# Weight streaming for the layer-1 feed-forward around the second-half cross-attention residual

A Trainium2 kernel in Tile, reviewed for correctness before it was run.

## The reference

~~~python
import jax, jax.numpy as jnp
from jax import lax
import numpy as np
D_MODEL = 1024
BATCH = 1
SEQ = 1024
DEPTH = 2
MEM_LEN = 256
N_EVEN = (DEPTH + 1) // 2
N_ODD = DEPTH // 2
EPS = 1e-6
A_HEADS = 4
A_WIDTH = D_MODEL // 2
HEAD_DIM = A_WIDTH // A_HEADS
IDX_HEADS = 16
IDX_DIM = 64
TOPK_MAX = 256
Q_BLOCK = 128
ROPE_THETA = 500000.0
POOL_WINDOWS = (2, 4, 8, 16)
B_WIDTH = D_MODEL - A_WIDTH
POOL_GROUP = B_WIDTH // len(POOL_WINDOWS)
AB_SIZES = (A_WIDTH, A_WIDTH, A_WIDTH, B_WIDTH, IDX_HEADS * IDX_DIM, IDX_HEADS, IDX_DIM)
IN_AB = sum(AB_SIZES)
AB_SPLITS = [int(s) for s in np.cumsum(AB_SIZES)[:-1]]
D_CONV = D_MODEL
CONV_WIDTH = 31
C_HEADS = 4
C_HEAD_DIM = D_MODEL // C_HEADS
D_FF = -(-8 * D_MODEL // (3 * 256)) * 256
kernel_name = 'hybrid_dsa_pool_conformer_trunk'
def rmsnorm(x, g):
    xf = x.astype(jnp.float32)
    y = xf * lax.rsqrt(jnp.mean(xf * xf, axis=-1, keepdims=True) + EPS)
    return (y * g.astype(jnp.float32)).astype(x.dtype)
def layernorm(x, g, b):
    xf = x.astype(jnp.float32)
    mu = jnp.mean(xf, axis=-1, keepdims=True)
    var = jnp.mean(jnp.square(xf - mu), axis=-1, keepdims=True)
    y = (xf - mu) * lax.rsqrt(var + EPS)
    return (y * g.astype(jnp.float32) + b.astype(jnp.float32)).astype(x.dtype)
def rope_partial(x, pos):
    d = x.shape[-1]
    rot = d // 4
    half = rot // 2
    inv = ROPE_THETA ** (-jnp.arange(half, dtype=jnp.float32) * 2.0 / rot)
    ang = pos.astype(jnp.float32)[:, None] * inv[None, :]
    cos = jnp.cos(ang)[:, None, :]
    sin = jnp.sin(ang)[:, None, :]
    xf = x.astype(jnp.float32)
    x1, x2, rest = xf[..., :half], xf[..., half:rot], xf[..., rot:]
    out = jnp.concatenate([x1 * cos - x2 * sin, x2 * cos + x1 * sin, rest], axis=-1)
    return out.astype(x.dtype)
def dsa_attention(q, k, v, iq, iw, ik):
    bsz, t_len = q.shape[0], q.shape[1]
    topk = min(TOPK_MAX, t_len // 4)
    n_blocks = t_len // Q_BLOCK
    key_pos = jnp.arange(t_len)
    bidx = jnp.arange(bsz)[:, None, None]
    scale = HEAD_DIM ** -0.5
    def block(i):
        start = i * Q_BLOCK
        qb = lax.dynamic_slice_in_dim(q, start, Q_BLOCK, axis=1)
        iqb = lax.dynamic_slice_in_dim(iq, start, Q_BLOCK, axis=1)
        iwb = lax.dynamic_slice_in_dim(iw, start, Q_BLOCK, axis=1)
        qpos = start + jnp.arange(Q_BLOCK)
        s = jnp.einsum('bqhd,bsd->bqhs', iqb, ik).astype(jnp.float32)
        scores = jnp.einsum('bqhs,bqh->bqs', jax.nn.relu(s), iwb.astype(jnp.float32))
        causal = key_pos[None, :] <= qpos[:, None]
        scores = jnp.where(causal[None], scores, -jnp.inf)
        _, idx = lax.top_k(scores, topk)
        valid = idx <= qpos[None, :, None]
        ks = k[bidx, idx]
        vs = v[bidx, idx]
        logits = jnp.einsum('bqhd,bqkhd->bhqk', qb, ks).astype(jnp.float32) * scale
        logits = jnp.where(valid[:, None], logits, -jnp.inf)
        p = jax.nn.softmax(logits, axis=-1).astype(v.dtype)
        return jnp.einsum('bhqk,bqkhd->bqhd', p, vs)
    out = lax.map(block, jnp.arange(n_blocks))
    return jnp.transpose(out, (1, 0, 2, 3, 4)).reshape(q.shape)
def multiscale_pool(u, pool_w):
    t_len = u.shape[1]
    uf = u.astype(jnp.float32)
    cs = jnp.cumsum(uf, axis=1)
    t = jnp.arange(t_len)
    outs = []
    for g, w in enumerate(POOL_WINDOWS):
        sl = slice(g * POOL_GROUP, (g + 1) * POOL_GROUP)
        c = cs[..., sl]
        shifted = jnp.pad(c, ((0, 0), (w, 0), (0, 0)))[:, :t_len]
        cnt = jnp.minimum(t + 1, w).astype(jnp.float32)[None, :, None]
        outs.append((c - shifted) / cnt - uf[..., sl])
    pooled = jnp.stack(outs, axis=2).astype(u.dtype)
    y = jnp.einsum('btgc,gcd->btgd', pooled, pool_w)
    return y.reshape(u.shape)
def mixer_ab(xn, w_in, q_gain, k_gain, pool_w, pool_scale, w_out):
    bsz, t_len, _ = xn.shape
    proj = xn @ w_in
    q, k, v, u, iq, iw, ik = jnp.split(proj, AB_SPLITS, axis=-1)
    pos = jnp.arange(t_len)
    q = rope_partial(rmsnorm(q.reshape(bsz, t_len, A_HEADS, HEAD_DIM), q_gain), pos)
    k = rope_partial(rmsnorm(k.reshape(bsz, t_len, A_HEADS, HEAD_DIM), k_gain), pos)
    v = v.reshape(bsz, t_len, A_HEADS, HEAD_DIM)
    iq = rope_partial(iq.reshape(bsz, t_len, IDX_HEADS, IDX_DIM), pos)
    ik = rope_partial(ik.reshape(bsz, t_len, 1, IDX_DIM), pos)[:, :, 0]
    iw = iw * (IDX_HEADS ** -0.5 * IDX_DIM ** -0.5)
    a = dsa_attention(q, k, v, iq, iw, ik).reshape(bsz, t_len, A_WIDTH)
    b = multiscale_pool(u, pool_w) * pool_scale
    return jnp.concatenate([a, b], axis=-1) @ w_out
def conv_module(xn, w_in, b_in, dw_w, dw_b, ln_g, ln_b, w_out):
    h = xn @ w_in + b_in
    a, gate = jnp.split(h, 2, axis=-1)
    h = a * jax.nn.sigmoid(gate)
    h = lax.conv_general_dilated(
        h, dw_w[:, None, :], window_strides=(1,), padding=[(CONV_WIDTH - 1, 0)],
        dimension_numbers=('NWC', 'WIO', 'NWC'), feature_group_count=D_CONV) + dw_b
    h = jax.nn.silu(layernorm(h, ln_g, ln_b))
    return h @ w_out
def cross_attn(hn, memn, wq, wk, wv, q_gain, k_gain, wo):
    bsz, t_len, _ = hn.shape
    m_len = memn.shape[1]
    q = rmsnorm((hn @ wq).reshape(bsz, t_len, C_HEADS, C_HEAD_DIM), q_gain)
    k = rmsnorm((memn @ wk).reshape(bsz, m_len, C_HEADS, C_HEAD_DIM), k_gain)
    v = (memn @ wv).reshape(bsz, m_len, C_HEADS, C_HEAD_DIM)
    logits = jnp.einsum('bthd,bmhd->bhtm', q, k).astype(jnp.float32) * C_HEAD_DIM ** -0.5
    p = jax.nn.softmax(logits, axis=-1).astype(v.dtype)
    o = jnp.einsum('bhtm,bmhd->bthd', p, v).reshape(bsz, t_len, D_MODEL)
    return o @ wo
def swiglu(xn, w_gate, w_up, w_down):
    return (jax.nn.silu(xn @ w_gate) * (xn @ w_up)) @ w_down
def setup_inputs(seed: int = 0) -> dict:
    key = jax.random.key(seed)
    ks = iter(jax.random.split(key, 40))
    def dense(shape, fan_in):
        return jax.random.normal(next(ks), shape, jnp.float32) * fan_in ** -0.5
    def gain(shape):
        return 1.0 + 0.05 * jax.random.normal(next(ks), shape, jnp.float32)
    def bias(shape):
        return 0.02 * jax.random.normal(next(ks), shape, jnp.float32)
    return {
        'x': jax.random.normal(next(ks), (BATCH, SEQ, D_MODEL), jnp.float32),
        'mem': jax.random.normal(next(ks), (BATCH, MEM_LEN, D_MODEL), jnp.float32),
        'norm_mix': gain((DEPTH, D_MODEL)),
        'norm_cross': gain((DEPTH, D_MODEL)),
        'norm_mem': gain((DEPTH, D_MODEL)),
        'norm_ffn': gain((DEPTH, D_MODEL)),
        'w_in_ab': dense((N_EVEN, D_MODEL, IN_AB), D_MODEL),
        'a_q_norm': gain((N_EVEN, HEAD_DIM)),
        'a_k_norm': gain((N_EVEN, HEAD_DIM)),
        'pool_w': dense((N_EVEN, len(POOL_WINDOWS), POOL_GROUP, POOL_GROUP), POOL_GROUP),
        'pool_scale': gain((N_EVEN, B_WIDTH)),
        'w_out_ab': dense((N_EVEN, D_MODEL, D_MODEL), D_MODEL),
        'conv_w_in': dense((N_ODD, D_MODEL, 2 * D_CONV), D_MODEL),
        'conv_b_in': bias((N_ODD, 2 * D_CONV)),
        'conv_dw_w': dense((N_ODD, CONV_WIDTH, D_CONV), CONV_WIDTH),
        'conv_dw_b': bias((N_ODD, D_CONV)),
        'conv_ln_g': gain((N_ODD, D_CONV)),
        'conv_ln_b': bias((N_ODD, D_CONV)),
        'conv_w_out': dense((N_ODD, D_CONV, D_MODEL), D_CONV),
        'cross_wq': dense((DEPTH, D_MODEL, D_MODEL), D_MODEL),
        'cross_wk': dense((DEPTH, D_MODEL, D_MODEL), D_MODEL),
        'cross_wv': dense((DEPTH, D_MODEL, D_MODEL), D_MODEL),
        'cross_q_norm': gain((DEPTH, C_HEAD_DIM)),
        'cross_k_norm': gain((DEPTH, C_HEAD_DIM)),
        'cross_wo': dense((DEPTH, D_MODEL, D_MODEL), D_MODEL),
        'ffn_w_gate': dense((DEPTH, D_MODEL, D_FF), D_MODEL),
        'ffn_w_up': dense((DEPTH, D_MODEL, D_FF), D_MODEL),
        'ffn_w_down': dense((DEPTH, D_FF, D_MODEL), D_FF),
    }
def reference(x, mem, norm_mix, norm_cross, norm_mem, norm_ffn, w_in_ab, a_q_norm, a_k_norm,
              pool_w, pool_scale, w_out_ab, conv_w_in, conv_b_in, conv_dw_w, conv_dw_b,
              conv_ln_g, conv_ln_b, conv_w_out, cross_wq, cross_wk, cross_wv, cross_q_norm,
              cross_k_norm, cross_wo, ffn_w_gate, ffn_w_up, ffn_w_down):
    h = x
    for l in range(DEPTH):
        xn = rmsnorm(h, norm_mix[l])
        if l % 2 == 0:
            e = l // 2
            h = h + mixer_ab(xn, w_in_ab[e], a_q_norm[e], a_k_norm[e], pool_w[e],
                             pool_scale[e], w_out_ab[e])
        else:
            o = l // 2
            h = h + conv_module(xn, conv_w_in[o], conv_b_in[o], conv_dw_w[o], conv_dw_b[o],
                                conv_ln_g[o], conv_ln_b[o], conv_w_out[o])
        h = h + cross_attn(rmsnorm(h, norm_cross[l]), rmsnorm(mem, norm_mem[l]),
                           cross_wq[l], cross_wk[l], cross_wv[l], cross_q_norm[l],
                           cross_k_norm[l], cross_wo[l])
        h = h + swiglu(rmsnorm(h, norm_ffn[l]), ffn_w_gate[l], ffn_w_up[l], ffn_w_down[l])
    return h
_drawn_inputs = setup_inputs
def setup_inputs(seed=0):
    import zlib
    import numpy as np
    out = dict(_drawn_inputs(seed))
    spreads = {}
    factors = {'norm_cross': 8.0,
     'norm_mem': 5.986,
     'a_q_norm': 8.0,
     'a_k_norm': 8.0,
     'conv_b_in': 5.572,
     'conv_dw_b': 3.254,
     'conv_ln_b': 6.386,
     'cross_q_norm': 8.0,
     'cross_k_norm': 8.0}
    for name, (base, spread) in spreads.items():
        noise = np.random.default_rng([zlib.crc32(name.encode()), seed]).standard_normal(out[name].shape)
        drawn = base * np.exp(spread * noise) if base else spread * noise
        out[name] = __import__('jax').numpy.asarray(drawn.astype(out[name].dtype))
    for name, factor in factors.items():
        out[name] = (out[name] * factor).astype(out[name].dtype)
    return out
~~~

## The kernel before

This version deadlocked:

~~~text
DeadlockException: Deadlock detected!
Tile w_2557_16314 (needed by I-16315, InstActivation from kernel.py::76) is waiting for a slot of tag 'w' of pool 'common' (bufs=4); all of that tag's slots are held by w_2484_15953, w_2487_15985, w_2549_16248, w_2551_16253.
Tile raw_2565_16379 (needed by I-16380, InstDMACopy from kernel.py::87) is waiting for a slot of tag 'raw' of pool 'common' (bufs=2); all of that tag's slots are held by raw_2556_16312, raw_2558_16317.
If the tiles on a line above must be live at the same time, raise bufs= for their tag or give some of them another tag.
  line 1028, in kernel: nc = build(arrays)
  line 1022, in build: with tile.TileContext(nc, schedule_with_timeline_sim=True) as tc:
~~~

Parts that the change does not touch are left out, as marked.

~~~python
import math
from contextlib import ExitStack, contextmanager
import numpy as np
import concourse.bass as bass
import concourse.tile as tile
from concourse import mybir
from concourse.masks import make_identity
from concourse._compat import with_exitstack
F32 = mybir.dt.float32
F32R = mybir.dt.float32r
U32 = mybir.dt.uint32
I32 = mybir.dt.int32
AF = mybir.ActivationFunctionType
ALU = mybir.AluOpType
AX = mybir.AxisListType
P = 128
T = 1024
D = 1024
NK = D // P
HALF = 512
EPS = 1e-6
TOPK = 256
FILL = -3.4028234663852886e38
NEG = -1.0e37
NF = 22
MEM = 256
TAPS = 31
WINDOWS = (2, 4, 8, 16)
V_MIX, V_CROSS, V_MEM, V_FFN = 0, 16, 32, 48
V_AQ, V_AK, V_PS = 64, 65, 66
V_CB, V_DW, V_DB, V_LG, V_LB = 70, 86, 86 + 248, 342, 350
V_CQ, V_CK = 358, 362
NV = 366
@with_exitstack
def trunk_kernel(ctx: ExitStack, tc: tile.TileContext, io, dbg=None):
    nc = tc.nc
    uid = [0]
    def nm(s):
        uid[0] += 1
        return f"{s}_{uid[0]}"
    def pool(stack, name, **kw):
        return stack.enter_context(tc.tile_pool(name=name, bufs=1, reuse_waits="tile", **kw))
    PSUM = bass.MemoryType.PSUM
    cpool = ctx.enter_context(tc.tile_pool(name="const", bufs=1))
    com = pool(ctx, "common")
    dpool = ctx.enter_context(tc.tile_pool(name="spill", bufs=1, space=bass.MemoryType.DRAM))
    ps = pool(ctx, "ps", space=PSUM)
    def A(shape=(P, 1024), dt=F32, name="a"):
        return com.tile(list(shape), dt, tag="A", bufs=24, name=nm(name))
    def H(tag, shape=(P, 512), dt=F32):
        return com.tile(list(shape), dt, tag=tag, bufs={"sq": 3, "acc": 2, "xt": 3}[tag], name=nm(tag))
    def tiny(n=4, dt=F32, name="t"):
        return cpool.tile([P, 8], dt, tag="tiny", bufs=32, name=nm(name))[:, :n]
    def G(shape=(P, 512), name="g"):
        return ps.tile(list(shape), F32, tag="G", bufs=3, name=nm(name))
    def B(shape=(P, 512), name="b"):
        return ps.tile(list(shape), F32, tag="B", bufs=1, name=nm(name))
    def tap(name, ap):
        if dbg is not None and name in dbg:
            nc.sync.dma_start(dbg[name], ap)
    vecs = cpool.tile([P, NV], F32, name="vecs")
    nc.sync.dma_start(vecs, io["vecs"])
    ident = cpool.tile([P, P], F32, name="ident")
    make_identity(nc, ident)
    ones = cpool.tile([P, 1], F32, name="ones")
    nc.vector.memset(ones, 1.0)
    neghalf = cpool.tile([P, 8], F32, name="neghalf")
    nc.vector.memset(neghalf, -0.5)
    def vcol(c):
        return vecs[:, c:c + 1]
    def hs(half):
        return slice(half * HALF, (half + 1) * HALF)
    def tk(t):
        return slice(t * P, (t + 1) * P)
    def split(hi, lo, src, lo_eng=None):
        nc.scalar.activation(hi, src, AF.Copy)
        (lo_eng or nc.vector).tensor_tensor(lo, src, hi.bitcast(F32), op=ALU.subtract)
    class Stream:
        def __init__(self, alloc, ahead):
            self.src, self.alloc, self.ahead, self.made, self.at = [], alloc, ahead, [], 0
        def add(self, src, shape=(NK, P), eng=None):
            self.src.append((src, shape, eng))
        def _make(self):
            src, shape, eng = self.src[len(self.made)]
            n = shape[0] * shape[1]
            raw = com.tile([P] + list(shape), F32, tag="raw", bufs=2, name=nm("raw"))
            nc.sync.dma_start(raw, src)
            w = self.alloc(n)
            hi, lo = (w[:, i].rearrange("p (a b) -> p a b", b=shape[1]) for i in range(2))
            split(hi, lo, raw, eng)
            self.made.append((hi, lo))
        def prefetch(self, n):
            while len(self.made) < min(len(self.src), self.at + n):
                self._make()
        def next(self):
            self.prefetch(1 + self.ahead)
            w = self.made[self.at]
            self.made[self.at] = None
            self.at += 1
            return w
    W = Stream(lambda n: com.tile([P, 2, n], F32R, tag="w", bufs=4, name=nm("w")), 2)
    PL = nc.gpsimd
    def add_kv(l, eng):
        for m in range(NK):
            W.add(io["wk"][l, m], eng=eng)
        for n in range(2):
            for kp in range(4):
                W.add(io["wv"][l, n, kp], (2, HALF), eng)
    add_kv(0, PL)
    W.add(io["w_ikw"], (NK, 80), PL)
    for m in range(8):
        W.add(io["w0"][m], eng=PL)
    for m in (19, 18, 17, 16, 8, 9, 10, 11, 12, 13, 14, 15):
        W.add(io["w0"][m], eng=PL)
    for kp in range(4):
        W.add(io["w0v"][kp], (2, HALF), PL)
    add_kv(1, None)
    def add_ffn(l, chunks):
        for f in chunks:
            W.add(io["w_gate"][l, f])
            W.add(io["w_up"][l, f])
    def add_each(w):
        for m in range(w.shape[0]):
            W.add(w[m])
    def add_cross(l):
        for w in ("wq", "wq", "wo", "wo"):
            add_each(io[w][l])
    TAIL = [(f, f + 1) for f in range(18, NF, 2)]
    add_each(io["w_out"])
    add_cross(0)
    add_ffn(0, range(NF))
    add_ffn(0, TAIL[0])
    C1, C2, C3 = CC = 5, 6, 5
    add_each(io["conv_in"][:2 * C1])
    add_ffn(0, range(TAIL[1][0], NF))
    add_each(io["conv_in"][2 * C1:])
    add_each(io["conv_in"][:2 * C3])
    add_each(io["conv_out"])
    add_each(io["conv_in"][2 * C3:])
    add_each(io["wq"][1])
    add_each(io["wo"][1])
    add_each(io["conv_out"])
    add_each(io["wq"][1])
    add_ffn(1, range(2))
    add_each(io["wo"][1])
    add_ffn(1, range(2, NF))
    def mm3(out, lhs, rhs, first, last):
        (lh, ll), (rh, rl) = lhs, rhs
        nc.tensor.matmul(out, lh, rh, start=first, stop=False)
        nc.tensor.matmul(out, lh, rl, start=False, stop=False)
        nc.tensor.matmul(out, ll, rh, start=False, stop=last)
    def gemm_tile(out, w, xs, half, order=range(NK), cut=slice(None)):
        hi, lo = w
        for n, k in enumerate(order):
            xh, xl = xs(k, half)
            mm3(out, (hi[:, k], lo[:, k]), (xh[:, cut], xl[:, cut]), n == 0, n == NK - 1)
    def rstd_of(ss, n, inv, post=None):
        ms, rs = tiny(n, name="ms"), tiny(n, name="rs")
        nc.vector.tensor_scalar(ms, ss, inv, EPS, op0=ALU.mult, op1=ALU.add)
        nc.gpsimd.tensor_tensor(rs, ms, neghalf[:, :n], op=ALU.pow)
        if post is not None:
            nc.vector.tensor_scalar_mul(rs, rs, post)
        return rs
    def token_sums(out, src, n):
        for t in range(n // P):
            nc.tensor.matmul(out[:, t:t + 1], src[:, tk(t)], ones, start=True, stop=True)
    def broadcast(out, rs, cols):
        for i, c in enumerate(cols):
            nc.tensor.matmul(out[:, tk(i)], rs[:, c:c + 1].to_broadcast([P, P]), ident, start=True, stop=True)
    def sum_squares(src, n):
        acc = H("acc")
        for k in range(NK):
            d = acc if k == 0 else H("sq")
            nc.scalar.activation(d[:, :n], src(k), AF.Square)
            if k:
                nc.vector.tensor_tensor(acc[:, :n], acc[:, :n], d[:, :n], op=ALU.add)
        return acc
    def rms(src, n, gcol, dst):
        acc = sum_squares(src, n)
        nt = n // P
        st = B(name="st")
        token_sums(st, acc, n)
        rs = rstd_of(st[:, :nt], nt, 1.0 / D)
        bc = B(name="bc")
        broadcast(bc, rs, range(nt))
        for k in range(NK):
            t = H("xt")
            nc.vector.scalar_tensor_tensor(t[:, :n], src(k), vcol(gcol + k), bc[:, :n], op0=ALU.mult, op1=ALU.mult)
            hi, lo = dst(k)
            split(hi, lo, t[:, :n])
    def pairs(name):
        made = {}
        def get(k, half):
            if (k, half) not in made:
                made[k, half] = A((P, 2, HALF), F32R, name)
            t = made[k, half]
            return t[:, 0], t[:, 1]
        return get
    def normer(h, gcol, name):
        xn = pairs(name)
        return xn, lambda half: rms(lambda k: h(k, half), HALF, gcol, lambda k: xn(k, half))
    def ordered(tile_of, after=None):
        ws = {}
        for lo in (0, 4):
            for half in range(2):
                for m in range(lo, lo + 4):
                    if m not in ws:
                        ws[m] = W.next()
                    tile_of(m, half, ws[m])
                    if half:
                        del ws[m]
                if lo and after:
                    after(half)
    def load_mem(new):
        mem = [new((P, 4, MEM), F32, "mem") for _ in range(2)]
        for i in range(2):
            nc.sync.dma_start(mem[i], io["memT"][:, 4 * i:4 * i + 4])
        return mem
    def norm_mem(l, mem, new):
        mh = [new((P, 4, MEM), F32R, "mh") for _ in range(2)]
        ml = [new((P, 4, MEM), F32R, "ml") for _ in range(2)]
        rms(lambda k: mem[k // 4][:, k % 4], MEM, V_MEM + 8 * l,
            lambda k: (mh[k // 4][:, k % 4], ml[k // 4][:, k % 4]))
        return mh, ml
    def cross_k(l, mhl, kT, stat=B):
        mh, ml = mhl
        for hd in range(4):
            acc = H("acc")
            for j in range(2):
                m = 2 * hd + j
                w = W.next()
                p = G(name="pk")
                for k in range(NK):
                    mm3(p[:, :MEM], (w[0][:, k], w[1][:, k]),
                        (mh[k // 4][:, k % 4], ml[k // 4][:, k % 4]), k == 0, k == NK - 1)
                nc.scalar.activation(kT[m // 4][:, m % 4], p[:, :MEM], AF.Copy, scale=vcol(V_CK + 2 * l + j))
                d = H("sq") if j else acc
                nc.scalar.activation(d[:, :MEM], p[:, :MEM], AF.Square)
                if j == 0:
                    yield
            nc.vector.tensor_tensor(acc[:, :MEM], acc[:, :MEM], d[:, :MEM], op=ALU.add)
            st = stat(name="stk")
            token_sums(st, acc, MEM)
            rs = rstd_of(st[:, :2], 2, 1.0 / 256)
            yield
            bc = stat(name="bck")
            broadcast(bc, rs, range(2))
            for j in range(2):
                m = 2 * hd + j
                nc.vector.tensor_tensor(kT[m // 4][:, m % 4], kT[m // 4][:, m % 4], bc[:, :MEM], op=ALU.mult)
    def cross_v(l, mhl, v):
        mh, ml = mhl
        for n in range(2):
            ws = [W.next() for _ in range(4)]
            for t in range(2):
                p = G(name="pv")
                for k in range(NK):
                    w = ws[k // 2]
                    mm3(p, (mh[k // 4][:, k % 4, tk(t)], ml[k // 4][:, k % 4, tk(t)]),
                        (w[0][:, k % 2], w[1][:, k % 2]), k == 0, k == NK - 1)
                nc.scalar.activation(v[t][:, hs(n)], p, AF.Copy)
                yield
    kvd = [[dpool.tile([P, T], F32, name=f"kvd{l}{i}") for i in range(4)] for l in range(2)]
    def kv_spilled(l, mhl, new=A, stat=G):
        kT = [new((P, 4, MEM), F32, "kT") for _ in range(2)]
        yield from cross_k(l, mhl, kT, stat)
        for i in range(2):
            nc.sync.dma_start(kvd[l][i], kT[i].rearrange("p a b -> p (a b)"))
        v = [new((P, T), F32, "cv") for _ in range(2)]
        yield from cross_v(l, mhl, v)
        for i in range(2):
            nc.sync.dma_start(kvd[l][2 + i], v[i])
    def kv_load(l, right):
        kvp = pool(right, f"kv{l}", side="right")
        kv = [kvp.tile([P, T], F32, name=nm("kv")) for i in range(4)]
        for i in range(4):
            nc.sync.dma_start(kv[i], kvd[l][i])
        return [t.rearrange("p (a b) -> p a b", b=MEM) for t in kv[:2]], kv[2:]
    def mixer0(right):
        st = ExitStack()
        psx = pool(st, "psx0", space=PSUM)
        def X(name="px"):
            return psx.tile([P, 1024], F32, tag="X", bufs=2, name=nm(name))
        p0 = ExitStack()
        mp = pool(p0, "mem0")
        def M(shape, dt, name):
            return mp.tile(list(shape), dt, name=nm(name))
        mem = load_mem(M)
        W.prefetch(1)
        xt = [A(name="x") for _ in range(NK)]
        for half in range(2):
            for k in range(NK):
                nc.sync.dma_start(xt[k][:, hs(half)], io["xT"][:, k, hs(half)])
        xn, norm = normer(lambda k, half: xt[k][:, hs(half)], V_MIX, "xn")
        mhl = norm_mem(0, mem, M)
        norm(0)
        for i, _ in enumerate(kv_spilled(0, mhl, M, B)):
            if i == 7:
                norm(1)
        p0.close()
        scp = pool(st, "scores")
        p1 = ExitStack()
        ikp = pool(p1, "indexer")
        ciq, siq = (ikp.tile([P, T], F32, name=n) for n in ("ciq", "siq"))
        ikh, ikl = (ikp.tile([P, T], F32R, name=n) for n in ("ikh", "ikl"))
        swap8 = [(i + 8) % 16 if i < 16 else i for i in range(32)]
        swap16 = [(i + 16) % 32 for i in range(32)]
        wk = W.next()
        ikr = A(name="ikr")
        for half in range(2):
            p = G(name="pik")
            gemm_tile(p[:80], wk, xn, half)
            nc.scalar.activation(ikr[:80, hs(half)], p[:80], AF.Copy)
        nc.sync.dma_start(ciq, io["rope_i"][0])
        nc.sync.dma_start(siq, io["rope_i"][1])
        def iq_gemm(m):
            w = W.next()
            pa, pb = G(name="pia"), G(name="pib")
            gemm_tile(pa[:, :256], w, xn, 0, cut=slice(256, 512))
            gemm_tile(pb, w, xn, 1)
            iq = A((P, T - TOPK), name="iq")
            nc.scalar.activation(iq[:, :256], pa[:, :256], AF.Copy)
            nc.scalar.activation(iq[:, 256:], pb, AF.Copy)
            return iq
        iqs = iq_gemm(0)
        iw = cpool.tile([P, 8, 16], F32, name="iw")
        for i in range(2, 8):
            p = B(name="piw")
            nc.tensor.transpose(p[:, :16], ikr[64:80, tk(i)], ident[64:80, 64:80])
            nc.vector.tensor_scalar_mul(iw[:, i], p[:, :16], 16 ** -0.5 * 64 ** -0.5)
        sh = A(name="iksh")
        nc.vector.stream_shuffle(sh[:64], ikr[:64], swap8)
        nc.gpsimd.tensor_tensor(ikr[:64], ikr[:64], ciq[:64], op=ALU.mult)
        nc.vector.tensor_tensor(sh[:64], sh[:64], siq[:64], op=ALU.mult)
        nc.vector.tensor_tensor(ikr[:64], ikr[:64], sh[:64], op=ALU.add)
        tap("ik", ikr[:64])
        nc.scalar.activation(ikh[:64], ikr[:64], AF.Copy)
        nc.scalar.activation(ikh[64:], ikr[:64], AF.Copy)
        nc.vector.tensor_tensor(ikl[:64], ikr[:64], ikh[:64].bitcast(F32), op=ALU.subtract)
        nc.scalar.activation(ikl[64:], ikl[:64].bitcast(F32), AF.Copy)
        QI = T - TOPK
        lo64, hi64 = slice(0, 64), slice(64, 128)
        sc = {i: scp.tile([P, (i + 1) * P], F32, name=f"sc{i}") for i in range(2, 8)}
        for m in range(8):
            iq = iqs
            sh = A((P, QI), name="iqsh")
# ... lines 347 to 356 left out
            for i in range(2, 8):
                nk = (i + 1) * P
                for j, own in enumerate((lo64, hi64)):
                    q0 = i * P - TOPK
                    p = X("psc")
                    for c in range(0, nk, 512):
                        n = min(512, nk - c)
                        nc.tensor.matmul(p[:, c:c + n], stk[j][:, q0:q0 + P], ikh[:, c:c + n], start=True, stop=False)
                        last = nc.tensor.matmul(p[:, c:c + n], stk[j][own, q0:q0 + P], ikl[own, c:c + n], start=False, stop=True)
                    r = ikp.tile([P, nk], F32, tag="r", bufs=3, name=nm("r"))
                    nc.scalar.activation(r, p[:, :nk], AF.Relu)
# ... lines 368 to 378 left out
        BATCH = ((5, 6, 7), (2, 3, 4))
        keyp = pool(st, "keys")
        junk = [keyp.tile([P, T], U16, name=f"junk{i}") for i in range(2)]
        key = {i: keyp.tile([P, (i + 1) * P], U16, name=f"key{i}") for i in range(2, 8)}
# ... lines 383 to 386 left out
        def top_k(bt):
            n = len(bt)
            def col(dt, name):
                return cpool.tile([P, n], dt, name=nm(name))
# ... lines 391 to 439 left out
        cqk, sqk = (pp.tile([32, T], F32, name=n) for n in ("cqk", "sqk"))
        nc.sync.dma_start(cqk, io["rope_q"][0])
        nc.sync.dma_start(sqk, io["rope_q"][1])
        poolw = pp.tile([P, 4, P], F32, name="poolw")
        nc.sync.dma_start(poolw, io["pool_w"])
        poolrc = pp.tile([P, 4, 16], F32, name="poolrc")
        nc.sync.dma_start(poolrc, io["pool_rc"])
        rsq = cpool.tile([P, 8, 4], F32, name="rsq")
        qd = dpool.tile([P, 8, 4, P], F32, name="qd")
        bd = [dpool.tile([P, T], F32, name=f"bd{h}") for h in range(4)]
        def ptile(name):
            return pp.tile([P, T], F32, tag="t", bufs=3, name=nm(name))
# ... lines 452 to 460 left out
        def pool_in(g):
# ... lines 462 to 477 left out
            def out():
                p = X("pb")
                for half in range(2):
                    nc.tensor.matmul(p[:, hs(half)], poolw[:, g], cur[:, hs(half)], start=True, stop=True)
                nc.scalar.activation(u, p, AF.Copy, scale=vcol(V_PS + g))
                tap(f"b{g}", u)
# ... lines 484 to 538 left out
        diag = cpool.tile([P, P], F32, name="diag")
# ... lines 540 to 542 left out
        def softmax(i, hd, bias, qb, small):
# ... lines 544 to 546 left out
            for c in range(0, nk, 512):
                n = min(512, nk - c)
                nc.tensor.matmul(p[:, c:c + n], qb[:, hd], kT[hd][:, c:c + n], start=True, stop=True)
            l = ap.tile([P, nk], F32, tag="L", bufs=4, name=nm("L"))
            if bias is None:
# ... lines 552 to 575 left out
        def attend(i, bias):
            qb = ap.tile([P, 4, P], F32, tag="qb", bufs=3, name=nm("qb"))
# ... lines 578 to 598 left out
        for bt in BATCH:
            found = top_k(bt)
            for i in bt:
# ... lines 602 to 606 left out
                al = cpool.tile([P, 1], F32, name=nm("al"))
# ... lines 608 to 621 left out
        ht = [hp.tile([P, T], F32, name=nm("h")) for _ in range(NK)]
# ... lines 623 to 626 left out
        for g in range(4):
            b = com.tile([P, T], F32, tag="raw", bufs=2, name=nm("b"))
# ... lines 629 to 645 left out
    def X(shape=(P, 512), name="px"):
        return psx[0].tile(list(shape), F32, tag="X", bufs=4, name=nm(name))
# ... lines 648 to 716 left out
    class FFN:
        def __init__(self, l, h, xn, down):
# ... lines 719 to 721 left out
            self.WD = Stream(lambda n: wdp.tile([P, 2, n], F32R, tag="wd", bufs=2, name=nm("wd")), 2)
            for f in down:
                self.WD.add(io["w_down"][l, f], (1, D))
        def up(self, f, half, last, new=None):
            if f not in self.wgu:
                self.wgu[f] = W.next(), W.next()
# ... lines 728 to 738 left out
        def down(self, grp, half, last):
# ... lines 740 to 750 left out
            if last:
                for f in grp:
                    del self.wd[f]
        def groups(self, chunks, started=False):
            for f0 in chunks[::2]:
                grp = (f0, f0 + 1)
                if f0 == 0:
                    for half in range(2):
                        for f in grp:
                            if half or not started:
                                self.up(f, half, half)
                else:
                    for f in grp:
                        for half in range(2):
                            self.up(f, half, half)
                for half in range(2):
                    self.down(grp, half, half)
    def conv_in(xn, half, dst, tiles=range(NK), between=None):
        for m in tiles:
            wa, wg = W.next(), W.next()
            pg, pa = G(name="pg"), G(name="pa")
            gemm_tile(pg, wg, xn, half)
            sg = H("xt")
            nc.scalar.activation(sg, pg, AF.Sigmoid, bias=vcol(V_CB + 8 + m))
            gemm_tile(pa, wa, xn, half)
            nc.vector.scalar_tensor_tensor(dst(m), pa, vcol(V_CB + m), sg, op0=ALU.add, op1=ALU.mult)
            if between and m in between:
                next(between[m], None)
    def taps(cw, src, dst, by_vector, by_pool):
        def dve(m, acc):
            for s in range(TAPS):
                cut, x = src(m, s)
                wcol = vcol(V_DW + 8 * (TAPS - 1 - s) + m)
                if s == 0:
                    nc.vector.tensor_scalar_mul(acc, x, wcol)
                else:
                    nc.vector.scalar_tensor_tensor(acc[:, cut], x, wcol, acc[:, cut], op0=ALU.mult, op1=ALU.add)
                yield
            nc.scalar.activation(dst(m), acc, AF.Identity, bias=vcol(V_DB + m))
        def gps(m, acc, pr):
            for s in range(TAPS):
                cut, x = src(m, s)
                wcol = vcol(V_DW + 8 * (TAPS - 1 - s) + m)
                if s == 0:
                    nc.scalar.activation(acc, x, AF.Copy, scale=wcol)
                else:
                    d = pr[s % len(pr)][:, cut]
                    nc.scalar.activation(d, x, AF.Copy, scale=wcol)
                    nc.gpsimd.tensor_tensor(acc[:, cut], acc[:, cut], d, op=ALU.add)
                yield
            nc.scalar.activation(dst(m), acc, AF.Identity, bias=vcol(V_DB + m))
        def chain(steps):
            for g in steps:
                yield from g
        lanes = [chain([dve(m, cw[0][:, j]) for m in by_vector[j]]) for j in range(2)]
        lanes.append(chain([gps(m, cw[1][:, 0], (cw[1][:, 1], cw[2][:, 0])) for m in by_pool]))
        while lanes:
            lanes = [g for g in lanes if next(g, lanes) is not lanes]
    def layer_norm(src, dst):
        acc = H("acc")
        nc.vector.tensor_tensor(acc, src(0), src(1), op=ALU.add)
        for m in range(2, NK):
            nc.vector.tensor_tensor(acc, acc, src(m), op=ALU.add)
        st = B(name="st")
        token_sums(st, acc, HALF)
        mu = tiny(4, name="mu")
        nc.vector.tensor_scalar_mul(mu, st[:, :4], 1.0 / D)
        yield
        bc = B(name="bmu")
        broadcast(bc, mu, range(4))
        for m in range(NK):
            nc.vector.tensor_tensor(src(m), src(m), bc, op=ALU.subtract)
        acc = sum_squares(src, HALF)
        st = B(name="st")
        token_sums(st, acc, HALF)
        rs = rstd_of(st[:, :4], 4, 1.0 / D)
        yield
        bc = B(name="brs")
        broadcast(bc, rs, range(4))
        for m in range(NK):
            t = H("xt")
            nc.vector.tensor_tensor(t, src(m), bc, op=ALU.mult)
            nc.scalar.activation(t, t, AF.Silu, scale=vcol(V_LG + m), bias=vcol(V_LB + m))
            split(*dst(m), t)
    stop = (dbg or {}).get("stop", 99)
    def finish(h, half):
        for m in range(NK):
            nc.sync.dma_start(io["out"][:, m, hs(half)], h(m, half))
    def done(h):
        for half in range(2):
            finish(h, half)
    PAD = TAPS - 1
    @contextmanager
    def later(n):
        at = tc.cur_priority
        tc.cur_priority = at + n
        yield
        tc.cur_priority = at
    right, pst = ExitStack(), ExitStack()
    hst, h, hn, kv = mixer0(right)
    if stop <= 1:
        done(h)
        hst.close()
        return right.close()
    psx = [pool(pst, "psx", space=PSUM)]
    o, q, attend = cross(0, hn, kv)
    for half in range(2):
        q(half)
        attend(half)
    right.close()
    xf, norm = normer(h, V_FFN, "xf")
    for half in range(2):
        residual(o, h, half)
        norm(half)
    if stop <= 2:
        done(h)
        hst.close()
        return pst.close()
    hd = [dpool.tile([P, T], F32, name=f"hd{m}") for m in range(NK)]
    xc, cnorm = normer(h, V_MIX + 8, "xc")
    def after0(half):
        cnorm(half)
        for m in range(NK):
            nc.sync.dma_start(hd[m][:, hs(half)], h(m, half))
    t1, late = TAIL[0], TAIL[1:]
    F = FFN(0, h, xf, [f for f in range(t1[0])] + 2 * [f for t in TAIL for f in t])
    F.groups(range(t1[0]))
    ups = [(f, 0) for t in TAIL for f in t] + [(f, 1) for f in t1]
    downs = list(TAIL)
    for n, (f, half) in enumerate(ups):
        F.up(f, half, True)
        if n >= 2 and n % 2 == 0:
            F.down(downs.pop(0), 0, True)
            if not downs:
                after0(0)
    F.down(t1, 1, True)
    cw = [A((P, 2, HALF), name="cw") for _ in range(3)]
    for t in cw:
        nc.gpsimd.memset(t[:, 0, :1], 0.0)
    glu = [A((P, 2, HALF), name="glu") for _ in range(4)]
    def glu0(m):
        return glu[m // 2][:, m % 2]
    C1, C2, C3 = CC
    conv_in(xc, 0, glu0, range(C1))
    for t in late:
        for f in t:
            F.up(f, 1, True)
        if t == late[-1]:
            conv_in(xc, 0, glu0, range(C1, C2))
        F.down(t, 1, True)
    after0(1)
    conv_in(xc, 0, glu0, range(C2, NK))
    gh = cw[2][:, 1, :NK * PAD].rearrange("p (m t) -> p m t", t=PAD)
    for m in range(NK):
        nc.scalar.activation(gh[:, m], glu0(m)[:, HALF - PAD:], AF.Copy)
    with later(3000):
        taps(cw, lambda m, s: (slice(s, HALF), glu0(m)[:, :HALF - s]), glu0, ((1, 3, 7), (2, 5)), (0, 4, 6))
    F.st.close()
    hst.close()
    hst = ExitStack()
    hp = pool(hst, "h1")
    ha = [hp.tile([P, HALF], F32, name=nm("ha")) for _ in range(NK)]
    gb = [hp.tile([P, PAD + HALF], F32, tag="hb", bufs=NK, name=nm("gb")) for _ in range(NK)]
    kv = kv_load(1, right)
    for m in range(NK):
        nc.scalar.activation(gb[m][:, :PAD], gh[:, m], AF.Copy)
    def glu1(m):
        return gb[m][:, PAD:]
    z = pairs("z")
    ln = layer_norm(glu0, lambda m: z(m, 0))
    conv_in(xc, 1, glu1, range(C3), {2: ln, 3: ln, 4: ln})
    hb = [hp.tile([P, PAD + HALF], F32, tag="hb", bufs=NK, name=nm("hb"))[:, :HALF] for _ in range(NK)]
    def h(m, half):
        return (ha, hb)[half][m]
    def conv_out(half):
        for m in range(NK):
            xr = H("xt")
            nc.sync.dma_start(xr, hd[m][:, hs(half)])
            p = G(name="pc")
            gemm_tile(p, W.next(), z, half)
            nc.vector.tensor_tensor(h(m, half), p, xr, op=ALU.add)
    hn, norm = normer(h, V_CROSS + 8, "hn")
    o, q, attend = cross(1, hn, kv)
    conv_out(0)
    norm(0)
    conv_in(xc, 1, glu1, range(C3, NK))
    with later(2000):
        taps(cw, lambda m, s: (slice(0, HALF), gb[m][:, PAD - s:PAD - s + HALF]), glu1, ((1, 4, 7), (2, 6)), (0, 3, 5))
    ln = layer_norm(glu1, lambda m: z(m, 1))
    q(0, {1: ln, 2: ln, 3: ln})
    xf, fnorm = normer(h, V_FFN + 8, "xf")
    attend(0)
    residual(o, h, 0)
    fnorm(0)
    conv_out(1)
    norm(1)
    q(1)
    attend(1)
    right.close()
    F = FFN(1, h, xf, range(NF))
    for f in range(2):
        F.up(f, 0, False, G)
    residual(o, h, 1)
    fnorm(1)
    F.groups(range(20), True)
    for half in range(2):
        for f in (20, 21):
            F.up(f, half, half)
        F.down((20, 21), half, half)
        finish(h, half)
    F.st.close()
    hst.close()
    pst.close()
def _blocks(w):
    k, m = w.shape
    return w.reshape(k // P, P, m // P, P).transpose(2, 1, 0, 3)
def _moving(w):
    n = w.shape[1]
    return w.reshape(4, 2, P, n // 512, 512).transpose(3, 0, 2, 1, 4)
def _cols(v):
    return v.reshape(-1, P).T
def _rope_tables(rot, rows):
    half = rot // 2
    inv = np.power(np.float32(500000.0), -np.arange(half, dtype=np.float32) * np.float32(2.0) / np.float32(rot))
    ang = np.arange(T, dtype=np.float32)[None, :] * inv.astype(np.float32)[:, None]
    cos, sin = np.cos(ang).astype(np.float32), np.sin(ang).astype(np.float32)
    c, s = np.ones((rows, T), np.float32), np.zeros((rows, T), np.float32)
    for r in range(0, rows, 64 if rot == 16 else 32):
        c[r:r + half], c[r + half:r + rot] = cos, cos
        s[r:r + half], s[r + half:r + rot] = -sin, sin
    return np.stack([c, s])
def host_arrays(x, mem, norm_mix, norm_cross, norm_mem, norm_ffn, w_in_ab, a_q_norm, a_k_norm, pool_w, pool_scale,
                w_out_ab, conv_w_in, conv_b_in, conv_dw_w, conv_dw_b, conv_ln_g, conv_ln_b, conv_w_out, cross_wq,
                cross_wk, cross_wv, cross_q_norm, cross_k_norm, cross_wo, ffn_w_gate, ffn_w_up, ffn_w_down):
    w = w_in_ab[0]
    a = {}
    a["xT"] = x[0].T.reshape(NK, P, T).transpose(1, 0, 2)
    a["memT"] = mem[0].T.reshape(NK, P, MEM).transpose(1, 0, 2)
    a["vecs"] = np.concatenate(
        [_cols(v) for v in (norm_mix, norm_cross, norm_mem, norm_ffn, a_q_norm, a_k_norm, pool_scale, conv_b_in,
                            conv_dw_w, conv_dw_b, conv_ln_g, conv_ln_b, cross_q_norm, cross_k_norm)], axis=1)
    a["w0"] = _blocks(np.concatenate([w[:, 2048:3072], w[:, 512:1024], w[:, 0:512], w[:, 1536:2048]], axis=1))
    a["w0v"] = _moving(w[:, 1024:1536])[0]
    a["w_ikw"] = np.concatenate([w[:, 3088:3152], w[:, 3072:3088]], axis=1).reshape(NK, P, 80).transpose(1, 0, 2)
    a["pool_w"] = pool_w[0].transpose(1, 0, 2)
    t = np.arange(16)
    a["pool_rc"] = np.broadcast_to(
        np.stack([(1.0 / np.minimum(t + 1, n)).astype(np.float32) for n in WINDOWS]), (P, 4, 16))
    a["rope_i"] = _rope_tables(16, P)
    a["rope_q"] = _rope_tables(32, 32)
    a["w_out"] = _blocks(w_out_ab[0])
    ci = _blocks(conv_w_in[0])
    a["conv_in"] = np.stack([ci[:NK], ci[NK:]], axis=1).reshape(2 * NK, P, NK, P)
    a["conv_out"] = _blocks(conv_w_out[0])
    a["wq"] = np.stack([_blocks(v) for v in cross_wq])
    a["wk"] = np.stack([_blocks(v) for v in cross_wk])
    a["wv"] = np.stack([_moving(v) for v in cross_wv])
    a["wo"] = np.stack([_blocks(v) for v in cross_wo])
    a["w_gate"] = np.stack([_blocks(v) for v in ffn_w_gate])
    a["w_up"] = np.stack([_blocks(v) for v in ffn_w_up])
    a["w_down"] = ffn_w_down.reshape(2, NF, P, D)
    return {k: np.ascontiguousarray(v) for k, v in a.items()}
def build(arrays, dbg_shapes=None, stop=99):
    import concourse.bacc as bacc
    nc = bacc.Bacc("TRN2", target_bir_lowering=False, num_devices=1)
    io = {k: nc.dram_tensor(f"in_{k}", v.shape, mybir.dt.from_np(v.dtype), kind="ExternalInput").ap()
          for k, v in arrays.items()}
    io["out"] = nc.dram_tensor("out_0_dram", (P, NK, T), F32, kind="ExternalOutput").ap()
    dbg = {"stop": stop}
    for k, shape in (dbg_shapes or {}).items():
        dbg[k] = nc.dram_tensor(f"dbg_{k}", shape, F32, kind="ExternalOutput").ap()
    with tile.TileContext(nc, schedule_with_timeline_sim=True) as tc:
        trunk_kernel(tc, io, dbg)
    return nc
def kernel(**inputs):
    from concourse.bass_utils import run_bass_kernel_spmd
    arrays = host_arrays(**{k: np.asarray(v) for k, v in inputs.items()})
    nc = build(arrays)
    r = run_bass_kernel_spmd(nc, [{f"in_{k}": v for k, v in arrays.items()}], core_ids=[0])
    out = r.results[0]["out_0_dram"]
    return np.ascontiguousarray(out.transpose(1, 0, 2).reshape(D, T).T).reshape(1, T, D)
~~~

## The change

Two gate/up chunks of the layer-1 feed-forward run on the first token half before the second half's cross-attention residual, so that TensorE has work in that stretch. The change gives up the weights of those two chunks after the first half, leaving the four `w` slots free for the `wo` blocks. The same chunks are put in the weight stream a second time after `wo`, and the second half reads them again. The cost is four extra weight loads and splits.

~~~diff
--- before.py
+++ after.py
@@ -142,9 +142,9 @@
     add_each(io["conv_out"])
     add_each(io["wq"][1])
     add_ffn(1, range(2))
     add_each(io["wo"][1])
-    add_ffn(1, range(2, NF))
+    add_ffn(1, range(NF))
     def mm3(out, lhs, rhs, first, last):
         (lh, ll), (rh, rl) = lhs, rhs
         nc.tensor.matmul(out, lh, rh, start=first, stop=False)
         nc.tensor.matmul(out, lh, rl, start=False, stop=False)
@@ -948,9 +948,9 @@
     attend(1)
     right.close()
     F = FFN(1, h, xf, range(NF))
     for f in range(2):
-        F.up(f, 0, False, G)
+        F.up(f, 0, True, G)
     residual(o, h, 1)
     fnorm(1)
     F.groups(range(20), True)
     for half in range(2):
~~~

## The check

The check is the build for the chip, then a run in the instruction-level simulator with its race detector on. The run must end, and the outputs must be finite and agree with the reference within bounds. The ways it can end:

A. it passes
B. a data race: two accesses to the same memory (SBUF, PSUM or DRAM) that nothing orders, a PSUM bank conflict among them
C. a semaphore race: a wait that different increments can meet, or an increment or clear that is not ordered with a wait and can change what the wait sees
D. deadlock or hang: instructions wait on each other for ever, whether the build finds the cycle, the simulator stops, or the run times out
E. NaN or inf turns up in an output or on the way
F. wrong values: finite, but they differ from the reference by more than the check allows
G. a read of memory that was never written or still holds another tile's data, or an access out of bounds
H. the build refuses the kernel: no space, an operand or instruction that the hardware rules do not allow, or a check of the builder such as low-precision accumulation
I. the chip stops the program with an error

## The review, before the run

**The old cycle.** Tag `w` has `bufs=4`. `F.up(0, 0, False, G)` and `F.up(1, 0, False, G)` kept gate and up of f=0 and f=1, which is four tiles. Their next readers were `up(0,1)` and `up(1,1)`, which need `fnorm(1)`. That needs `residual(o, h, 1)`, which needs `wo` tiles in the same tag. The names in the message fit: four `w` tiles held, then the next `w`, with `raw` full behind it.

**Slots after the change.** The early `up` calls are now the last readers of those four tiles. They depend on `xf` half 0, written earlier by `fnorm(0)`, and on G banks. Nothing they need comes later in the code.
- The order of `w` tiles is f0g, f0u, f1g, f1u, wo0..wo7, f0g', f0u', f1g', f1u', f2g, and so on.
- wo0 takes f0g's slot after `up(0,0)`.
- Each residual step should free one block, so wo4 and later follow.
- f2g takes the slot of f0g', freed by `up(0,1)`.

No tile waits for a later one.

**Stream count.** Order matters because `W.next()` is purely positional.
- The source after the second layer-1 `wq` is 4 (`add_ffn(1, range(2))`), 8 (`wo`), then 44 (`add_ffn(1, range(NF))`).
- The early ups take 4 and `residual` takes 8.
- `groups(range(20), True)` skips half 0 of f=0,1. At half 1 it finds `f not in self.wgu` and takes 4, in the order f0, f1.
- f=2..19 take 36 and the closing loop for (20, 21) takes 4. The sum is 44, so no chunk meets the wrong weights and the stream does not run dry.

**Meaning of `last`.** The body of `up` is partly hidden. Layer 0 already calls `F.up(f, half, True)` on half 0 for f=18..21 and later on half 1 with reloaded weights from the stream. The flag is therefore already used in this way. The half-0 activation must outlive the call in both uses, since `down` reads it afterwards.

**`raw` and `wd`.** `raw` has two slots, shared by both streams. WD is first fetched inside `down((0,1), 0)`. At that point wd2 and wd3 can hold both raw slots until the two `down` halves finish. Those halves need only f=0,1 activations and w tiles placed earlier. Layer 0 has the same shape, so this is safe.

**Tag A, 24 slots.** If `o` half 1 and the activations live there, the count is 8 for `xf` half 0, about 8 for `o` half 1 and 2 early activations. `fnorm(1)` adds 8 only after `residual` has finished with `o`. Then it is 16 for `xf` plus 4 per group, so two groups fit.

**PSUM.** G has 3 banks, B 1 and X 4, which is all eight banks. The early ups use two G banks each, released by evacuation. No allocation changed.

**The final chunk pair.** f=20 and f=21 hold four `w` tiles over both halves, but the stream is empty by then, so nothing waits for them. `finish(h, half)` follows the `down` of its half.

**Races and uninitialised reads.** The weights are read-only DRAM inputs, so a second load conflicts with nothing. Tile orders the new tiles like any others. No new spill, alias or partial tile appears.

**Numerics.** Both halves use the same `split` and `mm3`, and reloaded weights give the same hi/lo pairs. No result changes in meaning.

**Space.** No tag, size or pool changed. The earlier build traced the whole kernel and reached scheduling.

**Least trusted place.** The stretch after the old deadlock point was never scheduled in the earlier build: `residual(o, h, 1)`, `fnorm(1)` and the layer-1 groups. Hidden lines in `up`, `down` and `residual` could hold another slot. Layer 0 runs the same functions, though not with early ups placed before a residual. The rest of the kernel, with top-k and the taps, has not been shown to pass the simulator here.

Chances: A 0.76, B 0.03, C 0.01, D 0.08, E 0.01, F 0.05, G 0.03, H 0.02, I 0.01.

Forecast: A

## The result

The version passed the check.

## Why

**The cycle that was there.** In code order, the early calls `F.up(0, 0, False, G)` and `F.up(1, 0, False, G)` come first. Then comes `residual(o, h, 1)`, then `fnorm(1)`, then the second-half `up` calls inside `F.groups`. The earlier calls kept gate and up of f=0 and f=1, which is all of tag `w` (`bufs=4`). Their last readers stood in `F.groups`, behind a residual that needs `wo` tiles of the same tag. So the holders were first written before the waiter, and could be freed only after it.

The tile numbers agree.
- `next()` runs `self.prefetch(1 + self.ahead)` with `ahead` 2, so each call makes the block two places further on.
- `w_2549` and `w_2551` are two apart, as two `W.next()` calls in a row give. These are the calls for f=0, which make f=1's pair.
- `w_2484` and `w_2487` lie further back, as f=0's pair does when it is made during the preceding `wq` blocks.
- The calls for f=1 then make wo0 and wo1. This fits `raw_2556`, `w_2557` and `raw_2558`. `raw_2565` would be wo2.

Part of this count passes through bodies that are left out, so it is a fit and not a proof.

**What holds now.** With `True`, the early calls are the last readers of those four tiles. wo0 and wo1 are made at the start of `up(1, 0)`, when `up(0, 0)` has already been traced, so f=0's two slots serve them. wo2 and wo3 use f=1's slots. From wo4 on, each block follows a residual step that is already past, if `residual`, whose body is left out, reads one block per step. On that reading every awaited release of tag `w` in this stretch precedes its waiter in code order.

**The stream count.** `W.next()` goes by position alone.
- The source supplies 4 (`add_ffn(1, range(2))`), then 8 for `wo`, then 44 (`add_ffn(1, range(NF))`).
- The early calls take 4 and the residual 8.
- In the groups, f=0 and f=1 take 4 at half 1, and f=2 to 19 take 36. The closing loop takes 4, which makes 44.

The test `if f not in self.wgu` lets the second half fetch again. Layer 0 uses the same habit: its tail calls `F.up(f, half, True)` on half 0 and reloads later.

**Small slips (not run).**
- Changing the flag alone leaves 40 blocks for 44 calls. f=0's second half would take f=2's weights, and `self.made[self.at]` would run past its list while the kernel is traced.
- Changing the list alone keeps the four slots held, so the cycle stays.
- Putting the second copy before `wo` gives the residual feed-forward weights. The blocks share the shape `(NK, P)`, so no shape check would object, and the values would be wrong.

**Shared `raw`.** Both streams use two `raw` slots. Inside `down` for (0, 1), the raw tiles of wd2 and wd3 can hold both until wd0 and wd1 are released. That release needs the activations of f=0 and f=1 and `w` blocks made earlier, and nothing in the printed lines makes it wait on a later `raw`.

**End of the stream.** f=20 and f=21 hold four `w` tiles over both halves, with no block left to wait behind them.

**What decides.** The earlier run deadlocked and this one passed, with two lines changed together. No run shows either line alone. The runs do not settle how much slack tag `A` has, what the four extra loads cost, or whether the early chunks still save time.

## On a chip

The pass says nothing of time on a chip: whether the four reloaded blocks hide behind the matmuls is not run, and the Trainium skill's "SBUF — State Buffer" gives each transfer a fixed cost of about 2 µs. Whether a chip rounds the `F32R` hi/lo pairs of `split` as the simulator does is also open; nothing shown decides it.

## The review in hindsight

The forecast was right. Two steps decided it: naming the early `up` calls as "the last readers of those four tiles", and the sum 4 + 36 + 4 = 44 against `add_ffn(1, range(NF))`. Together they close the deadlock and the positional shift of the weights. Pointing to layer 0, where the same flag is already used on half 0, rightly carried the hidden body of `up`.

One gap is real. "The names in the message fit" is said without a count. The look-ahead of two in `next()` was not used. It places wo0's first write at the start of `up(1, 0)`, after `up(0, 0)`, and it explains why f=1's pair is `w_2549` and `w_2551` and wo0's `raw` is `raw_2556`. Working this out would have tied the message more closely to the four tiles, though partly through bodies that are left out, and could have lowered the chance left on D.

The sums for tag `A` rest on bodies that are left out. The review marked them with "if", which is fair.

## What to carry to other kernels

When tiles of one tag are kept across a stage that needs the same tag, list for each holder its last reader in code order. If that reader stands after the stage, check that the slots left over are enough for the stage; if they are not, more slots, another tag, another order or an early release with a reload are the ways to look at. When a stream is read by position, change the list and the consumers together, and sum supply against calls for every phase. Count look-ahead fetches too, because they move the first write of a tile, and so its wait for a slot, ahead of its use.
